# A change to a kernel

A Trainium2 kernel in Tile. Each change is traced through the code before it is run; then its result is given, and at the end why.

## The inputs

From the reference program:

~~~python
D_MODEL = 2048
BATCH = 1
SEQ = 512
DEPTH = 1
CHUNK = 64
CONV_WIDTH = D_MODEL
CONV_K = 3
SSM_WIDTH = D_MODEL // 2
SSM_GROUP = 16
SSM_GROUPS = SSM_WIDTH // SSM_GROUP
SSM_STATE = 64
DT_MIN = 0.001
DT_MAX = 0.1
RMS_EPS = 1e-6
_SIZES = (CONV_WIDTH, CONV_WIDTH, CONV_WIDTH, CONV_WIDTH,
          SSM_WIDTH, SSM_WIDTH,
          D_MODEL, D_MODEL)
N_IN = int(sum(_SIZES))
SPLITS = tuple(int(s) for s in np.cumsum(_SIZES)[:-1])
kernel_name = "hybrid_conv_s5_gated_encoder"
_drawn_inputs = setup_inputs
def setup_inputs(seed: int = 0) -> dict:
    key = jax.random.key(seed)
    ks = jax.random.split(key, 20)
    f32 = jnp.float32
    n = lambda k, shape, s: jax.random.normal(k, shape, f32) * s
    res_scale = 1.0 / math.sqrt(2.0 * DEPTH)
    G, P, c = SSM_GROUPS, SSM_STATE, SSM_GROUP
    a_im_base = math.pi * jnp.arange(P, dtype=f32)
    return {
        "x": n(ks[0], (BATCH, SEQ, D_MODEL), 1.0),
        "norm_g": 1.0 + n(ks[1], (DEPTH, D_MODEL), 0.02),
        "w_in": n(ks[2], (DEPTH, D_MODEL, N_IN), D_MODEL ** -0.5),
        "conv_w": n(ks[3], (DEPTH, CONV_K, CONV_WIDTH), CONV_K ** -0.5),
        "w_out_a": n(ks[4], (DEPTH, CONV_WIDTH, D_MODEL), CONV_WIDTH ** -0.5),
        "a_re": -0.5 + n(ks[5], (DEPTH, G, P), 0.01),
        "a_im": a_im_base + n(ks[6], (DEPTH, G, P), 0.01),
        "log_dt": jax.random.uniform(ks[7], (DEPTH, G), f32,
                                     math.log(DT_MIN), math.log(DT_MAX)),
        "b_re": n(ks[8], (DEPTH, G, P, c), (2.0 * c) ** -0.5),
        "b_im": n(ks[9], (DEPTH, G, P, c), (2.0 * c) ** -0.5),
        "c_re": n(ks[10], (DEPTH, G, c, P), (2.0 * P) ** -0.5),
        "c_im": n(ks[11], (DEPTH, G, c, P), (2.0 * P) ** -0.5),
        "d_skip": n(ks[12], (DEPTH, G, c), 1.0),
        "w_glu": n(ks[13], (DEPTH, SSM_WIDTH, SSM_WIDTH), SSM_WIDTH ** -0.5),
        "b_glu": n(ks[14], (DEPTH, SSM_WIDTH), 0.02),
        "w_out_b": n(ks[15], (DEPTH, SSM_WIDTH, D_MODEL), SSM_WIDTH ** -0.5),
        "w_o": n(ks[16], (DEPTH, D_MODEL, D_MODEL), D_MODEL ** -0.5 * res_scale),
        "final_g": 1.0 + n(ks[17], (D_MODEL,), 0.02),
    }
def setup_inputs(seed=0):
    import zlib
    import numpy as np
    out = dict(_drawn_inputs(seed))
    spreads = {}
    factors = {'norm_g': 5.742,
     'a_re': 64.0,
     'a_im': 64.0,
     'log_dt': 64.0,
     'b_re': 64.0,
     'b_im': 64.0,
     'c_re': 64.0,
     'c_im': 64.0,
     'b_glu': 200.0,
     'final_g': 22.465,
     'd_skip': 4.719,
     'w_glu': 6.535,
     'w_out_b': 4.125}
    for name, (base, spread) in spreads.items():
        noise = np.random.default_rng([zlib.crc32(name.encode()), seed]).standard_normal(out[name].shape)
        drawn = base * np.exp(spread * noise) if base else spread * noise
        out[name] = __import__('jax').numpy.asarray(drawn.astype(out[name].dtype))
    for name, factor in factors.items():
        out[name] = (out[name] * factor).astype(out[name].dtype)
    return out
~~~

## The kernel

This version passes the check below.

~~~python
from contextlib import ExitStack
import numpy as np
import concourse.bass as bass
import concourse.tile as tile
from concourse import mybir
from concourse._compat import with_exitstack
F32 = mybir.dt.float32
F32R = mybir.dt.float32r
I32 = mybir.dt.int32
AF = mybir.ActivationFunctionType
ALU = mybir.AluOpType
ADD, SUB, MUL = ALU.add, ALU.subtract, ALU.mult
P = 128
L = 512
D = 2048
KD = D // P
NG, NP, NC = 64, 64, 16
NQ = NG // 2
NB = 4
QB = NQ // NB
T = 4
NCH = L // T
SLOT = 1024
EPS = 1e-6
MAGIC = 12582912.0
RATE = 1.5
PRATE = 1.0
WARM = 9
class Ctx:
    pass
def _ew(nc):
    v = nc.vector
    def tt(o, a, b, op):
        return v.tensor_tensor(out=o, in0=a, in1=b, op=op)
    def ts(o, a, s1, op0, s2=None, op1=None):
        if op1 is None:
            return v.tensor_scalar(out=o, in0=a, scalar1=s1, scalar2=None, op0=op0)
        return v.tensor_scalar(out=o, in0=a, scalar1=s1, scalar2=s2, op0=op0, op1=op1)
    def stt(o, a, s, b, op0, op1):
        return v.scalar_tensor_tensor(out=o, in0=a, scalar=s, in1=b, op0=op0, op1=op1)
    return tt, ts, stt
def ssm_params(c, par, scratch):
    nc = c.nc
    tt, ts, stt = _ew(nc)
    W = 96
    a_t = c.r4.tile([P, 3, W], F32, tag="r4", name="ssm_par")
    keep = c.r4.tile([P, 14, 2, NQ], F32, tag="r4", name="ssm_keep")
    pw, ap, coef = keep[:, 0:5], keep[:, 5:13], keep[:, 13]
    nc.gpsimd.dma_start(a_t, par)
    views = []
    def new():
        if not views:
            blk = c.r4.tile([P, 10, W], F32, tag="r4", name="ssm_tmp")
            views.extend(blk[:, i, :] for i in range(9, -1, -1))
        return views.pop()
    are, aim, ldt = (a_t[:, i, :] for i in range(3))
    yield
    def exp(x):
        xc, n, t, y, r, z = new(), new(), new(), new(), new(), new()
        ts(xc, x, -150.0, ALU.max, 150.0, ALU.min)
        ts(n, xc, 1.44269504088896341, MUL, MAGIC, ADD)
        ts(n, n, MAGIC, SUB)
        stt(r, n, -0.693359375, xc, MUL, ADD)
        stt(r, n, 2.12194440e-4, r, MUL, ADD)
        yield
        tt(z, r, r, MUL)
        ts(y, r, 1.9875691500e-4, MUL)
        for co in (1.3981999507e-3, 8.3334519073e-3, 4.1665795894e-2, 1.6666665459e-1):
            stt(y, y, co, r, ADD, MUL)
        stt(y, y, 5.0000001201e-1, z, ADD, MUL)
        tt(y, y, r, ADD)
        ts(y, y, 1.0, ADD)
        yield
        for _ in range(2):
            ts(t, n, -127.0, ALU.max, 127.0, ALU.min)
            tt(n, n, t, SUB)
            e = t.bitcast(I32)
            ts(z, t, 127.0, ADD, 8388608.0, MUL)
            nc.vector.tensor_copy(e, z)
            tt(y, y, t, MUL)
        yield
        return y
    def sincos(x):
        n, r, z, t = new(), new(), new(), new()
        s, co, b0, b1 = new(), new(), new(), new()
        ts(n, x, 0.636619772367581343, MUL, MAGIC, ADD)
        ts(n, n, MAGIC, SUB)
        stt(r, n, -1.5703125, x, MUL, ADD)
        stt(r, n, -4.837512969970703125e-4, r, MUL, ADD)
        stt(r, n, -7.54978995489188216e-8, r, MUL, ADD)
        tt(z, r, r, MUL)
        yield
        ts(t, z, -1.9515295891e-4, MUL)
        stt(t, t, 8.3321608736e-3, z, ADD, MUL)
        stt(t, t, -1.6666654611e-1, z, ADD, MUL)
        tt(t, t, r, MUL)
        tt(s, t, r, ADD)
        ts(t, z, 2.443315711809948e-5, MUL)
        stt(t, t, -1.388731625493765e-3, z, ADD, MUL)
        stt(t, t, 4.166664568298827e-2, z, ADD, MUL)
        ts(t, t, -0.5, ADD)
        tt(t, t, z, MUL)
        ts(co, t, 1.0, ADD)
        yield
        ts(t, n, 0.25, MUL, -0.375, ADD)
        ts(t, t, MAGIC, ADD)
        ts(t, t, MAGIC, SUB)
        stt(n, t, -4.0, n, MUL, ADD)
        ts(b1, n, 0.5, MUL, -0.25, ADD)
        ts(b1, b1, MAGIC, ADD)
        ts(b1, b1, MAGIC, SUB)
        stt(b0, b1, -2.0, n, MUL, ADD)
        ts(b1, b1, -2.0, MUL, 1.0, ADD)
        yield
        ts(t, b0, -1.0, MUL, 1.0, ADD)
        sn, cs = r, z
        tt(n, s, b0, MUL)
        tt(sn, s, t, MUL)
        tt(cs, co, t, MUL)
        tt(co, co, b0, MUL)
        tt(sn, sn, co, ADD)
        tt(cs, cs, n, SUB)
        tt(sn, sn, b1, MUL)
        tt(cs, cs, b1, MUL)
        yield
        return sn, cs
    def cmul(o_re, o_im, ar, ai, br, bi, t):
        tt(o_re, ar, br, MUL)
        tt(t, ai, bi, MUL)
        tt(o_re, o_re, t, SUB)
        tt(o_im, ar, bi, MUL)
        tt(t, ai, br, MUL)
        tt(o_im, o_im, t, ADD)
    dt = yield from exp(ldt)
    lre, lim = new(), new()
    tt(lre, are, dt, MUL)
    tt(lim, aim, dt, MUL)
    er = yield from exp(lre)
    sn, cs = yield from sincos(lim)
    p1r, p1i, t = new(), new(), new()
    tt(p1r, er, cs, MUL)
    tt(p1i, er, sn, MUL)
    yield
    d, rc, nr, cfr, cfi = new(), new(), new(), new(), new()
    tt(d, are, are, MUL)
    tt(t, aim, aim, MUL)
    tt(d, d, t, ADD)
    nc.vector.reciprocal(out=rc, in_=d)
    tt(t, d, rc, MUL)
    ts(t, t, -1.0, MUL, 2.0, ADD)
    tt(rc, rc, t, MUL)
    ts(nr, p1r, 1.0, SUB)
    tt(cfr, nr, are, MUL)
    tt(t, p1i, aim, MUL)
    tt(cfr, cfr, t, ADD)
    tt(cfr, cfr, rc, MUL)
    tt(cfi, p1i, are, MUL)
    tt(t, nr, aim, MUL)
    tt(cfi, cfi, t, SUB)
    tt(cfi, cfi, rc, MUL)
    yield
    E = slice(0, NQ)
    nc.vector.memset(pw[:, 0, 0, :], 1.0)
    nc.vector.memset(pw[:, 0, 1, :], 0.0)
    nc.vector.tensor_copy(pw[:, 1, 0, :], p1r[:, E])
    nc.vector.tensor_copy(pw[:, 1, 1, :], p1i[:, E])
    t32 = t[:, E]
    for o, a, b in ((2, 1, 1), (3, 2, 1), (4, 2, 2)):
        cmul(pw[:, o, 0, :], pw[:, o, 1, :], pw[:, a, 0, :], pw[:, a, 1, :],
             pw[:, b, 0, :], pw[:, b, 1, :], t32)
        yield
    nc.vector.tensor_copy(coef[:, 0, :], cfr[:, E])
    nc.vector.tensor_copy(coef[:, 1, :], cfi[:, E])
    nc.vector.tensor_copy(ap[:, 0], pw[:, 4])
    for o, a, b in ((1, 0, 0), (2, 1, 0), (3, 1, 1), (4, 3, 0), (5, 3, 1), (6, 3, 2), (7, 3, 3)):
        cmul(ap[:, o, 0, :], ap[:, o, 1, :], ap[:, a, 0, :], ap[:, a, 1, :],
             ap[:, b, 0, :], ap[:, b, 1, :], t32)
        yield
    H = slice(0, NG)
    S = slice(NQ, W)
    wn = c.r4.tile([P, T, 2, NP], F32, tag="r4", name="ssm_wn")
    nc.vector.tensor_copy(wn[H, T - 1, 0, :], cfr[H, S])
    nc.vector.tensor_copy(wn[H, T - 1, 1, :], cfi[H, S])
    for s in range(T - 2, -1, -1):
        cmul(wn[H, s, 0, :], wn[H, s, 1, :], wn[H, s + 1, 0, :], wn[H, s + 1, 1, :],
             p1r[H, S], p1i[H, S], t[H, S])
        yield
    nc.gpsimd.dma_start(scratch, wn[H])
    c.pw, c.coef, c.ap = pw, coef, ap
    yield
class Block:
    def __init__(self, c, b, uy, scratch, bs_d, be_d, ce_d, d_d, msk):
        self.c, self.b, self.uy, self.scratch = c, b, uy, scratch
        self.bs_d, self.be_d, self.ce_d, self.d_d, self.msk = bs_d, be_d, ce_d, d_d, msk
        self.q0 = b * QB
        self.rows = slice(b * 32, (b + 1) * 32)
    def new(self, shape, name):
        t = self.c.r4.tile(shape, F32, tag="r4", name="ssm_" + name)
        return t
    def front(self):
        c, nc, b, q0, msk = self.c, self.c.nc, self.b, self.q0, self.msk
        tt, ts, stt = _ew(nc)
        u4 = self.u4 = self.new([P, QB, NCH], "u4")
        for s in range(T):
            nc.gpsimd.dma_start(u4[s * 32:(s + 1) * 32], self.uy[self.rows, :, s, :])
        wb = self.new([P, QB, 2, NP], "wb")
        sc = self.scratch.rearrange("(q g) s r p -> s g q (r p)", g=2)
        for s in range(T):
            for g2 in range(2):
                r0 = s * 32 + g2 * 16
                nc.gpsimd.dma_start(
                    wb[r0:r0 + 16].rearrange("c q r p -> c q (r p)"),
                    sc[s, g2, q0:q0 + QB, :].unsqueeze(0).to_broadcast([16, QB, 2 * NP]))
        bs = self.new([P, QB, 2, NP], "bs")
        nc.gpsimd.dma_start(bs, self.bs_d[b])
        smal = self.new([P, QB, 2, 2, NC], "bc")
        nc.gpsimd.dma_start(smal[:, :, 0], self.be_d[b])
        nc.gpsimd.dma_start(smal[:, :, 1], self.ce_d[b])
        yield
        self.F = []
        cr, ci = smal[:, :, 1, 0, :], smal[:, :, 1, 1, :]
        shp = [P, QB, NC]
        ft = self.new([P, QB, 5, NC], "ft")
        for ri in range(2):
            f = self.new([P, QB, 5, NC], "f")
            for tau in range(5):
                pr = c.pw[:, tau, 0, q0:q0 + QB].unsqueeze(2).to_broadcast(shp)
                pi = c.pw[:, tau, 1, q0:q0 + QB].unsqueeze(2).to_broadcast(shp)
                tt(ft[:, :, tau, :], ci, pi if ri == 0 else pr, MUL)
                tt(f[:, :, tau, :], cr, pr if ri == 0 else pi, MUL)
                if tau == 2:
                    yield
            if ri == 0:
                tt(f, f, ft, SUB)
            else:
                fl = f.rearrange("p q t c -> p (q t c)")
                stt(fl, fl, -1.0, ft.rearrange("p q t c -> p (q t c)"), MUL, SUB)
            self.F.append(f)
            yield
        br, bi = smal[:, :, 0, 0, :], smal[:, :, 0, 1, :]
        kr = c.coef[:, 0, q0:q0 + QB].unsqueeze(2).to_broadcast(shp)
        ki = c.coef[:, 1, q0:q0 + QB].unsqueeze(2).to_broadcast(shp)
        self.bb = bb = [self.new([P, QB, T, 2, NC], "bb") for _ in range(2)]
        bt = [ft[:, :, i, :] for i in range(4)]
        tt(bt[0], br, kr, MUL)
        tt(bt[1], bi, ki, MUL)
        tt(bt[2], br, ki, MUL)
        tt(bt[3], bi, kr, MUL)
        tt(bt[0], bt[0], bt[1], SUB)
        tt(bt[2], bt[2], bt[3], ADD)
        for ri in range(2):
            nc.gpsimd.memset(bb[ri], 0.0)
            for g2 in range(2):
                hp = slice(g2 * 64, (g2 + 1) * 64)
                nc.scalar.copy(bb[ri][hp, :, :, g2, :],
                               bt[2 * ri][hp].unsqueeze(2).to_broadcast([64, QB, T, NC]))
        yield
        self.sl = []
        tmp = self.new([P, QB, 2, NP], "t")
        for ri in range(2):
            if ri == 0:
                tt(tmp, wb, bs, MUL)
                tt(tmp[:, :, 0, :], tmp[:, :, 0, :], tmp[:, :, 1, :], SUB)
            else:
                tt(tmp[:, :, 0, :], wb[:, :, 0, :], bs[:, :, 1, :], MUL)
                tt(tmp[:, :, 1, :], wb[:, :, 1, :], bs[:, :, 0, :], MUL)
                tt(tmp[:, :, 0, :], tmp[:, :, 0, :], tmp[:, :, 1, :], ADD)
            yield
            m = self.new([P, QB, 2, NP], "sl")
            for g2 in range(2):
                nc.scalar.activation(m[:, :, g2, :], tmp[:, :, 0, :], AF.Copy, scale=msk[:, g2:g2 + 1])
            self.sl.append(m)
            yield
    def pe1(self):
        c, nc = self.c, self.c.nc
        self.hs = []
        for ri in range(2):
            h = self.new([P, QB, NCH], "h")
            for half in range(2):
                ps = c.psum()
                for i in range(4):
                    q = half * 4 + i
                    nc.tensor.matmul(ps[:, i * NCH:(i + 1) * NCH],
                                     self.sl[ri][:, q].rearrange("p g s -> p (g s)"),
                                     self.u4[:, q, :], start=True, stop=True)
                nc.scalar.copy(h[:, half * 4:half * 4 + 4, :].rearrange("p q k -> p (q k)"), ps)
                yield
            self.hs.append(h)
        kp = self.kp = c.psum()
        for q in range(QB):
            for ri in range(2):
                nc.tensor.matmul(kp[:, q * 64:(q + 1) * 64],
                                 self.bb[ri][:, q].rearrange("p t g c -> p (t g c)"),
                                 self.F[ri][:, q, 0:T].rearrange("p t c -> p (t c)"),
                                 start=ri == 0, stop=ri == 1)
        yield
    def post(self):
        c, nc, msk = self.c, self.c.nc, self.msk
        tt, ts, stt = _ew(nc)
        mi = self.mi = self.new([P, QB, T, 2, NC], "mi")
        nc.gpsimd.memset(mi, 0.0)
        kv = self.kp.rearrange("p (q t c) -> p q t c", t=T, c=NC)
        for s in range(T):
            hp = slice(s * 32, (s + 1) * 32)
            for g2 in range(2):
                ts(mi[hp, :, s:T, g2, :], kv[hp, :, 0:T - s, :], msk[hp, g2:g2 + 1], MUL)
            if s % 2:
                yield
        self.el = []
        for ri in range(2):
            e = self.new([P, QB, T, 2, NC], "el")
            nc.gpsimd.memset(e, 0.0)
            for g2 in range(2):
                hp = slice(g2 * 64, (g2 + 1) * 64)
                nc.scalar.copy(e[hp, :, :, g2, :], self.F[ri][hp, :, 1:5, :])
            self.el.append(e)
        yield
    def scan(self):
        c, nc, q0 = self.c, self.c.nc, self.q0
        tt, ts, stt = _ew(nc)
        NBK, BK = 16, 8
        hr, hi = (h.rearrange("p q (b i) -> p q b i", i=BK) for h in self.hs)
        tmp2 = self.new([P, 2, 4, QB * NBK], "t2")
        def apow(n, ri):
            return c.ap[:, n, ri, q0:q0 + QB]
        def step(k, n, dst, src, Ar, Ai):
            t = [tmp2[:, k % 2, j, 0:n] for j in range(4)]
            if n > QB:
                t = [v.rearrange("p (q b) -> p q b", q=QB) for v in t]
            (pr, pi), (dr, di) = src, dst
            tt(t[0], pr, Ar, MUL)
            tt(t[1], pi, Ai, MUL)
            tt(t[2], pr, Ai, MUL)
            tt(t[3], pi, Ar, MUL)
            tt(t[0], t[0], t[1], SUB)
            tt(t[2], t[2], t[3], ADD)
            tt(dr, dr, t[0], ADD)
            tt(di, di, t[2], ADD)
        shp = [P, QB, NBK]
        Ar, Ai = (apow(0, r).unsqueeze(2).to_broadcast(shp) for r in range(2))
        for i in range(1, BK):
            step(i, QB * NBK, (hr[:, :, :, i], hi[:, :, :, i]),
                 (hr[:, :, :, i - 1], hi[:, :, :, i - 1]), Ar, Ai)
            yield
        for k in range(1, NBK):
            step(k, QB, (hr[:, :, k, BK - 1], hi[:, :, k, BK - 1]),
                 (hr[:, :, k - 1, BK - 1], hi[:, :, k - 1, BK - 1]),
                 apow(BK - 1, 0), apow(BK - 1, 1))
            if k % 2 == 0:
                yield
        shp = [P, QB, NBK - 1]
        src = (hr[:, :, 0:NBK - 1, BK - 1], hi[:, :, 0:NBK - 1, BK - 1])
        for i in range(BK - 1):
            step(i, QB * (NBK - 1), (hr[:, :, 1:, i], hi[:, :, 1:, i]), src,
                 apow(i, 0).unsqueeze(2).to_broadcast(shp), apow(i, 1).unsqueeze(2).to_broadcast(shp))
            yield
    def pe2(self):
        c, nc, u4 = self.c, self.c.nc, self.u4
        tt, ts, stt = _ew(nc)
        ysb = self.new([P, QB, NCH], "y")
        for half in range(2):
            ps = c.psum()
            for i in range(4):
                q = half * 4 + i
                o = ps[:, i * NCH:(i + 1) * NCH]
                nc.tensor.matmul(o, self.mi[:, q].rearrange("p t g c -> p (t g c)"), u4[:, q, :],
                                 start=True, stop=False)
                for ri in range(2):
                    nc.tensor.matmul(o[:, 1:NCH], self.el[ri][:, q].rearrange("p t g c -> p (t g c)"),
                                     self.hs[ri][:, q, 0:NCH - 1], start=False, stop=ri == 1)
            for i in range(4):
                q = half * 4 + i
                stt(ysb[:, q, :], u4[:, q, :], self.d_d[:, self.q0 + q:self.q0 + q + 1],
                    ps[:, i * NCH:(i + 1) * NCH], MUL, ADD)
            yield
        for t_ in range(T):
            nc.gpsimd.dma_start(self.uy[self.rows, :, t_, :], ysb[t_ * 32:(t_ + 1) * 32])
        yield
def ssm_blocks(blocks):
    n = len(blocks)
    yield from blocks[0].front()
    for i, k in enumerate(blocks):
        yield from k.pe1()
        if i:
            yield from blocks[i - 1].pe2()
        yield from k.post()
        if i + 1 < n:
            yield from blocks[i + 1].front()
        yield from k.scan()
    for _ in range(4):
        yield
    yield from blocks[-1].pe2()
class WStream:
    def __init__(self, c, ahead):
        self.c, self.ahead = c, ahead
        self.todo, self.ready = [], []
    def add(self, src, resident=False):
        self.todo.append((src, resident))
    def load(self, first=None):
        if not self.todo:
            return
        c = self.c
        nc = c.nc
        src, resident = self.todo.pop(0)
        n = src.shape[1] * src.shape[2] if len(src.shape) == 3 else src.shape[1]
        flat = src.rearrange("p a b -> p (a b)") if len(src.shape) == 3 else src
        raw = c.wp.tile([P, SLOT], F32, tag="raw", bufs=2, name="w_raw")
        if resident:
            hi = c.r4.tile([P, SLOT], F32R, tag="r4", name="w_hi_r")
            lo = c.r4.tile([P, SLOT], F32R, tag="r4", name="w_lo_r")
        else:
            hi = c.wp.tile([P, SLOT], F32R, tag="hi", bufs=3, name="w_hi")
            lo = c.wp.tile([P, SLOT], F32R, tag="lo", bufs=3, name="w_lo")
        cuts = [0, 256, n] if first else [0, n]
        for a, b in zip(cuts, cuts[1:]):
            nc.sync.dma_start(raw[:, a:b], flat[:, a:b])
        if first:
            first()
        for a, b in zip(cuts, cuts[1:]):
            nc.scalar.copy(hi[:, a:b], raw[:, a:b])
            nc.vector.tensor_tensor(out=lo[:, a:b], in0=raw[:, a:b], in1=hi.bitcast(F32)[:, a:b], op=SUB)
        self.ready.append((hi, lo))
    def get(self):
        while len(self.ready) <= self.ahead and self.todo:
            self.load()
        return self.ready.pop(0)
@with_exitstack
def hybrid_kernel(ctx: ExitStack, tc: tile.TileContext, xT, x, cvec, fg, wu, wu7, wabc,
                  wgz, wgb, wga, wo, par, bs_d, be_d, ce_d, out):
    nc = tc.nc
    tt, ts, stt = _ew(nc)
    act = nc.scalar
    c = Ctx()
    c.nc = nc
    c.cst = ctx.enter_context(tc.tile_pool(name="cst", bufs=1))
    c.wp = ctx.enter_context(tc.tile_pool(name="wp", bufs=2))
    tp = ctx.enter_context(tc.tile_pool(name="tp", bufs=5))
    psp = ctx.enter_context(tc.tile_pool(name="ps", bufs=8, space=bass.MemoryType.PSUM))
    drp = ctx.enter_context(tc.tile_pool(name="dr", bufs=1, space=bass.MemoryType.DRAM))
    c.r4 = ctx.enter_context(tc.tile_pool(name="r4", bufs=36))
    uyp = tc.tile_pool(name="uyp", bufs=1)
    uyp_ctx = uyp.__enter__()
    def psum():
        t = psp.tile([P, L], F32, tag="ps", name="ps")
        return t
    c.psum = psum
    def tmp():
        t = tp.tile([P, L], F32, tag="tmp", name="tmp")
        return t
    def pair():
        t = c.r4.tile([P, 2, L], F32R, tag="r4", name="pair")
        return t
    def split(dst, src):
        act.copy(dst[:, 0], src)
        tt(dst[:, 1], src, dst[:, 0].bitcast(F32), SUB)
    W, W2 = WStream(c, 2), WStream(c, 0)
    for k in range(KD):
        W.add(wu[k])
    for h in range(2):
        W.add(wu7[h])
    for j in range(KD):
        for i in range(4):
            for h in range(2):
                W.add(wabc[j, i, h])
    for m in range(8):
        for h in range(2):
            W.add(wgz[m, 1 + h])
    for m in range(8):
        W.add(wgz[m, 0])
    for j in range(KD):
        for h in range(3):
            W.add(wgb[j, h])
    for j in range(KD):
        for h in range(4):
            W.add(wga[j, h])
    for n4 in range(4):
        for h in range(8):
            (W2 if n4 == 3 and h < 6 else W).add(wo[n4, h], resident=n4 == 3 and h < 6)
    cv_t = c.cst.tile([P, 106], F32, name="cvec_t")
    ng, cw = cv_t[:, 0:16], cv_t[:, 16:64].rearrange("p (k t) -> p k t", t=3)
    bgl, dsk, msk = cv_t[:, 64:72], cv_t[:, 72:104], cv_t[:, 104:106]
    nc.scalar.dma_start(cv_t, cvec)
    ones = c.cst.tile([P, P], F32, name="ones")
    nc.vector.memset(ones, 1.0)
    bgl0 = c.cst.tile([P, 1], F32, name="bgl0")
    nc.vector.memset(bgl0, 0.0)
    warm = c.cst.tile([P, 1], F32, name="warm")
    act.activation(warm, bgl0, AF.Tanh)
    wps = psum()
    for i in range(WARM):
        nc.tensor.matmul(wps[:, :P], ones, ones, start=True, stop=True)
    bgh = c.cst.tile([P, 8], F32, name="bgh")
    ts(bgh, bgl, 0.5, MUL)
    cvp = c.cst.tile([P, L + 2], F32, name="cvp")
    nc.vector.memset(cvp[:, 0:2], 0.0)
    scratch = drp.tile([NG, T, 2, NP], F32, name="ssm_scr")
    yag_d = [drp.tile([P, L], F32, name=f"yag{j}") for j in range(KD)]
    uy = uyp_ctx.tile([P, 8, T, NCH], F32, name="uy")
    bg = []
    owed = [0.0]
    def step(n=1.0):
        owed[0] += n
        while owed[0] >= 1.0:
            owed[0] -= 1.0
            while bg:
                try:
                    next(bg[0])
                    break
                except StopIteration:
                    bg.pop(0)
    def gemm(ps, acts, first=True, last=True, steps=0.0):
        hi, lo = W.get()
        hi, lo = (w.rearrange("p (k n) -> p k n", n=P) for w in (hi, lo))
        for k in range(8):
            a = acts[k]
            nc.tensor.matmul(ps, hi[:, k], a[:, 0], start=first and k == 0, stop=False)
            nc.tensor.matmul(ps, hi[:, k], a[:, 1], start=False, stop=False)
            nc.tensor.matmul(ps, lo[:, k], a[:, 0], start=False, stop=last and k == 7)
        step(steps)
    xs = []
    def load_x(k):
        if k % 2 == 0:
            xt = c.r4.tile([P, 2, L], F32, tag="r4", name="xt")
            xs.extend([xt[:, 0], xt[:, 1]])
        nc.sync.dma_start(xs[k], xT[:, k])
    ss = c.r4.tile([P, 2, L], F32, tag="r4", name="ss")
    rstd = ss[:, 1]
    ss = ss[:, 0]
    def square(k):
        if k == 0:
            act.activation(ss, xs[0], AF.Square)
        else:
            t = tmp()
            act.activation(t, xs[k], AF.Square)
            tt(ss, ss, t, ADD)
    hp = []
    def norm():
        ps = psum()
        nc.tensor.matmul(ps, ones, ss, start=True, stop=True)
        v, r, t = tmp(), tmp(), tmp()
        ts(v, ps, 1.0 / D, MUL, EPS, ADD)
        act.activation(t, v, AF.Sqrt)
        nc.vector.reciprocal(out=r, in_=t)
        yield
        tt(t, r, r, MUL)
        tt(t, t, v, MUL)
        ts(t, t, -0.5, MUL, 1.5, ADD)
        tt(rstd, r, t, MUL)
        yield
        for k in range(KD):
            t = tmp()
            stt(t, xs[k], ng[:, k:k + 1], rstd, MUL, MUL)
            h = pair()
            split(h, t)
            hp.append(h)
            yield
    pu = [psum() for _ in range(7)]
    bg.append(ssm_params(c, par, scratch))
    nrm = norm()
    xgs = []
    def scale_x(k):
        if k < KD:
            xg = pair()
            if k == 0:
                ts(xg[:, 0], xs[k], ng[:, k:k + 1], MUL)
            else:
                act.activation(xg[:, 0], xs[k], AF.Copy, scale=ng[:, k:k + 1])
            stt(xg[:, 1], xs[k], ng[:, k:k + 1], xg[:, 0].bitcast(F32), MUL, SUB)
            xgs.append(xg)
    load_x(0)
    W.load(first=lambda: scale_x(0))
    load_x(1)
    load_x(2)
    for k in range(KD):
        for i in range(2 * k + 3, min(2 * k + 5, KD)):
            load_x(i)
        xg = xgs.pop(0)
        hi, lo = W.get()
        for i in ((1, 2) if k == 0 else (k + 2,)):
            scale_x(i)
        for m in range(7):
            cs = slice(m * P, (m + 1) * P)
            nc.tensor.matmul(pu[m], hi[:, cs], xg[:, 0], start=k == 0, stop=False)
            nc.tensor.matmul(pu[m], hi[:, cs], xg[:, 1], start=False, stop=False)
            nc.tensor.matmul(pu[m], lo[:, cs], xg[:, 0], start=False, stop=k == KD - 1)
        for i in range(2 * k, min(2 * k + 2, KD)):
            square(i)
        if k >= 8:
            for _ in range(2):
                next(nrm, None)
        elif k >= 2:
            step(PRATE)
    for _ in nrm:
        pass
    for m in range(7):
        tt(uy[:, m], pu[m].rearrange("p (k s) -> p s k", s=T),
           rstd.rearrange("p (k s) -> p s k", s=T), MUL)
    ps = psum()
    gemm(ps, hp[:8], last=False)
    gemm(ps, hp[8:], first=False)
    act.copy(uy[:, 7], ps.rearrange("p (k s) -> p s k", s=T))
    yg = []
    def gelu(m):
        y = uy[:, m].rearrange("p s k -> p k s")
        t, u = tmp(), tmp()
        t3, u3 = (v.rearrange("p (k s) -> p k s", s=T) for v in (t, u))
        act.activation(t3, y, AF.Square)
        ts(t, t, 0.044715, MUL, 1.0, ADD)
        tt(t3, t3, y, MUL)
        yield
        act.activation(u, t, AF.Tanh, scale=0.7978845608028654)
        stt(t3, u3, 1.0, y, ADD, MUL)
        g = pair()
        split(g, t)
        yg.append(g)
        yield
    bg.append(ssm_blocks([Block(c, b, uy, scratch, bs_d, be_d, ce_d, dsk, msk) for b in range(NB)]))
    for m in range(8):
        bg.append(gelu(m))
    for j in range(KD):
        for i in range(4):
            ps = psum()
            gemm(ps, hp[:8], last=False, steps=RATE)
            gemm(ps, hp[8:], first=False, steps=RATE)
            if i == 0:
                cg = tmp()
                act.copy(cg, ps)
            elif i == 1:
                tt(cvp[:, 2:], ps, cg, MUL)
                cc = tmp()
                ts(cc, cvp[:, 0:L], cw[:, j, 0:1], MUL)
                stt(cc, cvp[:, 1:L + 1], cw[:, j, 1:2], cc, MUL, ADD)
                stt(cc, cvp[:, 2:L + 2], cw[:, j, 2:3], cc, MUL, ADD)
            elif i == 2:
                th = tmp()
                act.activation(th, ps, AF.Tanh, scale=0.5)
                stt(th, th, 1.0, ps, ADD, MUL)
                tt(cc, cc, th, MUL)
            else:
                ya = tmp()
                tt(ya, ps, cc, MUL)
                nc.gpsimd.dma_start(yag_d[j], ya)
    zb = []
    for m in range(8):
        ps = psum()
        gemm(ps, hp[:8], last=False, steps=RATE)
        gemm(ps, hp[8:], first=False, steps=RATE)
        if m % 2 == 0:
            zt = c.r4.tile([P, 2, L], F32, tag="r4", name="zb")
        tz = tmp()
        act.activation(tz, ps, AF.Tanh, scale=0.5)
        stt(zt[:, m % 2], tz, 1.0, ps, ADD, MUL)
        zb.append(zt[:, m % 2])
    while bg:
        step()
    yb = []
    for m in range(8):
        ps = psum()
        gemm(ps, yg)
        th, g = tmp(), tmp()
        act.activation(th, ps, AF.Tanh, scale=0.25, bias=bgh[:, m:m + 1])
        tt(g, yg[m][:, 0].bitcast(F32), yg[m][:, 1].bitcast(F32), ADD)
        stt(g, th, 1.0, g, ADD, MUL)
        tt(g, g, zb[m], MUL)
        b = pair()
        split(b, g)
        yb.append(b)
    uyp.__exit__(None, None, None)
    r4b = ctx.enter_context(tc.tile_pool(name="r4b", bufs=4))
    yap = []
    yraw = []
    def fetch():
        if len(yraw) < KD:
            t = tmp()
            nc.gpsimd.dma_start(t, yag_d[len(yraw)])
            yraw.append(t)
    def reload():
        k = len(yap)
        fetch()
        t = yraw[k]
        if k < 4:
            p = r4b.tile([P, 2, L], F32R, tag="r4", name="pair_b")
        else:
            p = pair()
        split(p, t)
        yap.append(p)
    tb = []
    for j in range(KD):
        ps = psum()
        gemm(ps, hp[:8], last=False)
        gemm(ps, hp[8:], first=False)
        th = tmp()
        act.activation(th, ps, AF.Tanh, scale=0.5)
        ps = psum()
        gemm(ps, yb)
        if j % 2 == 0:
            tbt = c.r4.tile([P, 2, L], F32, tag="r4", name="tb")
        stt(tbt[:, j % 2], th, 1.0, ps, ADD, MUL)
        tb.append(tbt[:, j % 2])
        if j == 7:
            fetch()
        elif j >= 8:
            reload()
    for j in range(KD):
        ps = psum()
        gemm(ps, hp[:8], last=False)
        gemm(ps, hp[8:], first=False)
        th = tmp()
        act.activation(th, ps, AF.Tanh, scale=0.5)
        while len(yap) < KD:
            reload()
        ps = psum()
        gemm(ps, yap[:8], last=False)
        gemm(ps, yap[8:], first=False)
        stt(th, th, 1.0, ps, ADD, MUL)
        stt(tb[j], tb[j], 0.25, th, MUL, ADD)
    mp = []
    for k in range(KD):
        p = pair()
        split(p, tb[k])
        mp.append(p)
    fgt = [r4b.tile([P, 1024], F32, tag="r4", name="fg") for _ in range(2)]
    for i in range(2):
        nc.gpsimd.dma_start(fgt[i], fg[:, i * 1024:(i + 1) * 1024].to_broadcast([P, 1024]))
    ot = []
    for t in range(4):
        for i in range(2):
            o = c.r4.tile([P, 1024], F32, tag="r4", name="o")
            nc.gpsimd.dma_start(o, x[t * P:(t + 1) * P, i * 1024:(i + 1) * 1024])
            ot.append(o)
    def omm(ps, t, w, kk, first, last, c0=0, c1=L):
        hi, lo = (v.rearrange("p (k n) -> p k n", n=L) for v in w)
        for k2 in range(2):
            a = mp[kk * 2 + k2]
            cs = slice(t * P, (t + 1) * P)
            nc.tensor.matmul(ps, a[:, 0, cs], hi[:, k2, c0:c1], start=first and k2 == 0, stop=False)
            nc.tensor.matmul(ps, a[:, 0, cs], lo[:, k2, c0:c1], start=False, stop=False)
            nc.tensor.matmul(ps, a[:, 1, cs], hi[:, k2, c0:c1], start=False, stop=last and k2 == 1)
    st = c.cst.tile([P, 4, 8], F32, name="st")
    def chunk(t, n4, a=0, b=L):
        return ot[t * 2 + n4 // 2][:, (n4 % 2) * L + a:(n4 % 2) * L + b]
    def gain(n4, a=0, b=L):
        return fgt[n4 // 2][:, (n4 % 2) * L + a:(n4 % 2) * L + b]
    def evac(ps, t, n4, i, a=0, b=L):
        o = chunk(t, n4, a, b)
        stt(o, ps, 0.25, o, MUL, ADD)
        sq = tmp()
        act.activation(sq[:, :b - a], o, AF.Square, accum_out=st[:, t, i:i + 1])
    def add_up(t, i, scale, bias):
        v = st[:, t, 5:6]
        tt(v, st[:, t, 0:1], st[:, t, 1:2], ADD)
        for n in range(2, i):
            tt(v, v, st[:, t, n:n + 1], ADD)
        ts(v, v, scale, MUL, bias, ADD)
    for n4 in range(3):
        pss = [psum() for _ in range(4)]
        for kk in range(8):
            w = W.get()
            for t in range(4):
                omm(pss[t], t, w, kk, kk == 0, kk == 7)
            if n4 == 1 and kk >= 4 or n4 == 2 and kk % 3 == 1:
                W2.load()
        for t in range(4):
            evac(pss[t], t, n4, n4)
    wl = []
    for t in range(4):
        parts = [(0, L)] if t < 3 else [(0, L // 2), (L // 2, L)]
        for n, (a, b) in enumerate(parts):
            ps = psum()[:, :b - a]
            for kk in range(8):
                if t == 0:
                    wl.append(W2.get() if kk < 6 else W.get())
                omm(ps, t, wl[kk], kk, kk == 0, kk == 7, a, b)
            if n == len(parts) - 1:
                add_up(t, 3 + n, 1.0 / D, EPS)
                for i in range(3):
                    tt(chunk(t, i), chunk(t, i), gain(i), MUL)
                if a:
                    tt(chunk(t, 3, 0, a), chunk(t, 3, 0, a), gain(3, 0, a), MUL)
            evac(ps, t, 3, 3 + n, a, b)
        last = st[:, t, 2 + len(parts):3 + len(parts)]
        v, r, s = (st[:, t, i:i + 1] for i in (5, 6, 7))
        stt(v, last, 1.0 / D, v, MUL, ADD)
        act.activation(s, v, AF.Sqrt)
        nc.vector.reciprocal(out=r, in_=s)
        stt(s, r, r, v, MUL, MUL)
        ts(s, s, -0.5, MUL, 1.5, ADD)
        tt(r, r, s, MUL)
        rows = out[t * P:(t + 1) * P]
        act.activation(chunk(t, 2), chunk(t, 2), AF.Copy, scale=r)
        for i in range(2):
            ts(chunk(t, i), chunk(t, i), r, MUL)
            nc.sync.dma_start(rows[:, i * L:(i + 1) * L], chunk(t, i))
        nc.scalar.dma_start(rows[:, 2 * L:3 * L], chunk(t, 2))
        stt(chunk(t, 3, a, b), chunk(t, 3, a, b), r, gain(3, a, b), MUL, MUL)
        if a:
            ts(chunk(t, 3, 0, a), chunk(t, 3, 0, a), r, MUL)
        nc.sync.dma_start(rows[:, 3 * L:], chunk(t, 3))
def _layout(inp):
    f = np.ascontiguousarray
    g = {k: np.asarray(v, dtype=np.float32) for k, v in inp.items()}
    x = g["x"].reshape(L, D)
    w_in = g["w_in"][0]
    uch = np.array([i4 * 256 + m * 32 + r for m in range(8) for i4 in range(4) for r in range(32)])
    def halves(w):
        K, N = w.shape
        return w.reshape(K // 1024, 8, P, N // P, P).transpose(3, 0, 2, 1, 4)
    v, bg, cg, za, u, zb, ga, gb = np.split(w_in, [2048, 4096, 6144, 8192, 9216, 10240, 12288], axis=1)
    u, zb = u[:, uch], zb[:, uch]
    wu = u.reshape(KD, P, 1024)[:, :, :896]
    wu7 = halves(u[:, 896:])[0]
    wabc = np.stack([halves(w) for w in (cg, v, za, bg)], axis=1)
    wgz = np.concatenate([halves(g["w_glu"][0][uch][:, uch]), halves(zb)], axis=1)
    wgb = np.concatenate([halves(gb), halves(g["w_out_b"][0][uch])], axis=1)
    wga = np.concatenate([halves(ga), halves(g["w_out_a"][0])], axis=1)
    wo = g["w_o"][0].reshape(8, 2, P, 4, L).transpose(3, 0, 2, 1, 4)
    xT = x.T.reshape(KD, P, L).transpose(1, 0, 2)
    def states(a):
        return a.reshape(NQ, 2, NP).transpose(1, 2, 0).reshape(P, NQ)
    ldt = np.broadcast_to(g["log_dt"][0][:, None], (NG, NP))
    par = np.stack([np.concatenate([states(a), np.concatenate([a, a], 0)], 1)
                    for a in (g["a_re"][0], g["a_im"][0], ldt)], 1)
    b6 = np.stack([g["b_re"][0], g["b_im"][0]], 0).reshape(2, NB, QB, 2, NP, NC)
    bs = np.broadcast_to(b6.transpose(1, 3, 5, 2, 0, 4)[:, None],
                         (NB, T, 2, NC, QB, 2, NP)).reshape(NB, P, QB, 2, NP)
    be = b6.transpose(1, 3, 4, 2, 0, 5).reshape(NB, P, QB, 2, NC)
    c6 = np.stack([g["c_re"][0], g["c_im"][0]], 0).reshape(2, NB, QB, 2, NC, NP)
    ce = c6.transpose(1, 3, 5, 2, 0, 4).reshape(NB, P, QB, 2, NC)
    cvec = np.zeros((P, 106), np.float32)
    cvec[:, 0:16] = g["norm_g"][0].reshape(KD, P).T
    cvec[:, 16:64] = g["conv_w"][0].reshape(3, KD, P).transpose(2, 1, 0).reshape(P, 48)
    cvec[:, 64:72] = g["b_glu"][0][uch].reshape(8, P).T
    cvec[:, 72:104] = np.tile(g["d_skip"][0].reshape(NQ, 2, NC).transpose(1, 2, 0).reshape(32, NQ), (T, 1))
    for r in range(P):
        cvec[r, 104 + (r // NC) % 2] = 1.0
    return {
        "xT": f(xT), "x": f(x), "cvec": cvec, "fg": f(g["final_g"].reshape(1, D)),
        "wu": f(wu), "wu7": f(wu7), "wabc": f(wabc), "wgz": f(wgz), "wgb": f(wgb),
        "wga": f(wga), "wo": f(wo), "par": f(par), "bs": f(bs), "be": f(be), "ce": f(ce),
    }
_INS = ["xT", "x", "cvec", "fg", "wu", "wu7", "wabc", "wgz", "wgb", "wga", "wo",
        "par", "bs", "be", "ce"]
def kernel(**inputs):
    import concourse.bacc as _bacc
    from concourse.bass_utils import run_bass_kernel_spmd as _run
    nc = _bacc.Bacc("TRN2", target_bir_lowering=False, num_devices=1)
    lay = _layout(inputs)
    arrays, args = {}, []
    for name in _INS:
        a = lay[name]
        arrays[f"in_{name}_dram"] = a
        args.append(nc.dram_tensor(f"in_{name}_dram", a.shape, mybir.dt.from_np(a.dtype),
                                   kind="ExternalInput").ap())
    args.append(nc.dram_tensor("out_0_dram", (L, D), F32, kind="ExternalOutput").ap())
    with tile.TileContext(nc) as tc:
        hybrid_kernel(tc, *args)
    r = _run(nc, [arrays], core_ids=[0])
    return np.asarray(r.results[0]["out_0_dram"]).reshape(1, L, D)
~~~

## The check

Each version is built for the chip and then run in the instruction-level simulator with its race detector on. The run must end, and the outputs must be finite and agree with the reference within bounds. A version can fail by a data race, a semaphore race, a deadlock, NaN or inf, wrong values, a read of memory that it has not written, or a refusal by the build. The simulator fills memory that was never written with NaN and refuses most reads of bytes that still belong to an earlier tile. Tile gives a tile its slot at its first write; tiles of one tag take their slots in the order in which the code first writes them, while other ready work may be reordered; a deadlock over slots is found when the kernel is built.

## Change 1, to the kernel above

~~~diff
--- before.py
+++ after.py
@@ -409,8 +409,8 @@
             hi = c.r4.tile([P, SLOT], F32R, tag="r4", name="w_hi_r")
             lo = c.r4.tile([P, SLOT], F32R, tag="r4", name="w_lo_r")
         else:
-            hi = c.wp.tile([P, SLOT], F32R, tag="hi", bufs=3, name="w_hi")
-            lo = c.wp.tile([P, SLOT], F32R, tag="lo", bufs=3, name="w_lo")
+            hi = c.wp.tile([P, SLOT], F32R, tag="hi", bufs=4, name="w_hi")
+            lo = c.wp.tile([P, SLOT], F32R, tag="lo", bufs=4, name="w_lo")
         cuts = [0, 256, n] if first else [0, n]
         for a, b in zip(cuts, cuts[1:]):
             nc.sync.dma_start(raw[:, a:b], flat[:, a:b])
@@ -418,7 +418,11 @@
             first()
         for a, b in zip(cuts, cuts[1:]):
             nc.scalar.copy(hi[:, a:b], raw[:, a:b])
-            nc.vector.tensor_tensor(out=lo[:, a:b], in0=raw[:, a:b], in1=hi.bitcast(F32)[:, a:b], op=SUB)
+            if first or resident:
+                nc.vector.tensor_tensor(out=lo[:, a:b], in0=raw[:, a:b], in1=hi.bitcast(F32)[:, a:b], op=SUB)
+            else:
+                nc.scalar.mul(lo[:, a:b], hi.bitcast(F32)[:, a:b], -1.0)
+                nc.gpsimd.dma_start(lo[:, a:b], flat[:, a:b], accum_op=ADD)
         self.ready.append((hi, lo))
     def get(self):
         while len(self.ready) <= self.ahead and self.todo:
@@ -437,7 +441,7 @@
     tp = ctx.enter_context(tc.tile_pool(name="tp", bufs=5))
     psp = ctx.enter_context(tc.tile_pool(name="ps", bufs=8, space=bass.MemoryType.PSUM))
     drp = ctx.enter_context(tc.tile_pool(name="dr", bufs=1, space=bass.MemoryType.DRAM))
-    c.r4 = ctx.enter_context(tc.tile_pool(name="r4", bufs=36))
+    c.r4 = ctx.enter_context(tc.tile_pool(name="r4", bufs=34))
     uyp = tc.tile_pool(name="uyp", bufs=1)
     uyp_ctx = uyp.__enter__()
     def psum():
@@ -453,7 +457,7 @@
     def split(dst, src):
         act.copy(dst[:, 0], src)
         tt(dst[:, 1], src, dst[:, 0].bitcast(F32), SUB)
-    W, W2 = WStream(c, 2), WStream(c, 0)
+    W, W2 = WStream(c, 3), WStream(c, 0)
     for k in range(KD):
         W.add(wu[k])
     for h in range(2):
~~~

### Trace

1. The diff, hunk by hunk.
 - `bufs=3` becomes `bufs=4` for tags `hi` and `lo` in pool `wp`: one more 4096-byte slot each per partition.
 - In `load`, the non-first, non-resident path writes `lo` as `nc.scalar.mul(lo, hi, -1.0)` and then a GpSimd DMA from `flat` with `accum_op=ADD`. The VectorE subtraction stays for first and resident loads.
 - Pool `r4` goes from 36 to 34 slots.
 - `WStream(c, 2)` becomes `WStream(c, 3)` for `W`.

2. Space. An `r4` slot is sized by its largest tile: `[P, SLOT]` is 1024*4 = 4096 bytes, `pair` is 2*512*4 = 4096, `wb` is 8*2*64*4 = 4096, and `keep` is 14*2*32*4 = 3584. Two slots fewer give back 8192 bytes, while one more `hi` and one more `lo` take 8192. The total is unchanged.

3. Do the weight slots suit an ahead of 3? The first trip starts with one loaded tile; `while len(self.ready) <= self.ahead` loads three more, and four are ready. One is popped, leaving three plus the current one: four tiles in four slots. At the next `get`, the load takes a slot whose last reader is a matmul already emitted by the previous trip. A middle trip repeats this. At the end, `wl` keeps two `W` tiles (h = 6 and 7 of n4 = 3) when `todo` is empty, so no further load wants a slot. That balance holds.

4. Is the new `lo` arithmetic right? `mul` writes -hi over `a:b`, then the DMA adds `flat`, giving raw - hi, the same value as `op=SUB` up to the rounding to F32R. For `wu` tiles n = 896 and only `[0:896]` is read (seven column blocks of 128). The DMA reads DRAM input that nothing writes. Each destination element is named once.

5. Is the DMA legal and ordered? The Trainium skill ties accumulate, and cast during DMA, to the GpSimd-issued path, which is used here. It also warns that an accumulate must not be in flight beside another access of the same bytes. Here the other accesses are the `mul` before and the matmuls after, all on one tile, and Tile draws these dependencies and waits. Whether the builder takes an F32 source into an F32R destination together with an accumulate is not decided by a printed line; the path supports both features separately.

6. Do 34 `r4` slots suffice early on? During `norm`, the holders are xt 8, ss 1, hp growing to 16, a few `xg`, and the SSM parameter tiles. The `xg` tiles retire as the pairs are made, and no certain excess is visible. In the `yb` loop: hp 16, yg 8, four `zb` tiles, and yb growing to 8. Because `zb` tiles retire every two trips, m = 0 holds 16+8+4+1 = 29 and m = 7 holds at most 16+8+1+8 = 33. That fits in 34.

7. First `KD` loop (`tb`). hp 16 and yb 8 stay live, since every trip calls `gemm(ps, hp[...])` and `gemm(ps, yb)`. A `tb` tile appears on each even j. `reload` runs from j = 8: k = 0..3 go to `r4b`, k = 4..7 go to `r4` at j = 12..15. At j = 12: 16+8+7+1 = 32. At j = 13: 33. At j = 14 the eighth `tb` tile makes 34. The `yap` pair of j = 14 is number 35, and that of j = 15 is number 36. Is this already a deadlock? Both can wait: the j = 15 gemms need only hp and yb, and no `tb` tile is requested at j = 15. After the last yb gemm, eight slots come free. This place therefore closes, at the cost of delay.

8. Second `KD` loop, j = 0. `while len(yap) < KD: reload()` brings `yap` to 16, of which four are in `r4b` and twelve in `r4`. Still live:
 - hp: 16. `gemm(ps, hp[:8], last=False)` runs in every trip up to j = 15.
 - tb: 8 tiles, updated by `stt(tb[j], tb[j], 0.25, th, MUL, ADD)` and read again by `split(p, tb[k])` after the loop.
 - yap: 12, read by every trip's `gemm(ps, yap[8:], first=False)`.
 The sum is 16+8+12 = 36 against 34. In code order, the fifteenth and sixteenth `yap` pairs find no slot.

9. Can reordering free two slots? Nothing of `tb` frees before the loop ends, and no `yap` pair frees before j = 15. An hp pair frees only when the hp gemms of j = 15 have run. Could those run ahead of the stalled j = 0 `yap[8:]` gemm? Each stalled gemm holds its PSUM tile and its `hi`/`lo` weights. `psp` has 8 banks and each trip's `yap` tile would stay open; the weight slots are 4, and each stalled trip pins one `hi` and one `lo`. After four stalled trips no weight tile can be placed, so the hp gemms of trips past the fourth have no weights. Trip 15 is unreachable. The wait is circular: yap 14 and 15 wait for hp to end, hp waits for weight slots, the weight slots wait for the gemm that reads yap 14 and 15.

10. Remaining place, the output GEMM. mp 16, ot 8, and six resident loads of `w_hi_r` and `w_lo_r`, 12 tiles. `W2.load()` runs at n4 = 1, kk 4..7 (four) and at n4 = 2, kk = 1 and 4 (two; kk = 7 finds an empty list). That is 16+8+12 = 36 again. The mp pairs are needed until the last t and the `ot` chunks each until its own t, and t = 0 needs all six resident pairs before it finishes. This is a second shortage of two, met later.

11. Weighing. The slot arithmetic is neutral in bytes but not in count: 36 was the exact live need in two phases. The step 8 shortage comes first and holds on every schedule. The F32R accumulate is a lesser doubt. The forecast is a deadlock over `r4` slots, found when the kernel is built.

Verdict before the run: it deadlocks (chance of passing: 4 in 100).

### Result

The version deadlocked.

~~~text
DeadlockException: Deadlock detected!
Tile fg_11669 (needed by I-11671, InstDMACopy from kernel.py::728) is waiting for a slot of tag 'r4' of pool 'r4b' (bufs=4); all of that tag's slots are held by pair_b_8776, pair_b_8879, pair_b_8983, pair_b_9086.
Tile pair_9600 (needed by I-9601, InstTensorCopy from kernel.py::458) is waiting for a slot of tag 'r4' of pool 'r4' (bufs=34); all of that tag's slots are held by pair_591, pair_596, pair_632, pair_637, pair_673, pair_678, pair_714, pair_719, pair_755, pair_760, pair_793, pair_798, pair_831, pair_836, pair_841, pair_846, pair_9190, pair_9293, pair_9397, pair_9500, pair_9570, pair_9575, pair_9580, pair_9585, pair_9590, pair_9595, tb_7982, tb_8179, tb_8376, tb_8573, tb_8772, tb_8979, tb_9186, tb_9393.
Tile tmp_9994 (needed by I-9995, InstActivation from kernel.py::713) is waiting for a slot of tag 'tmp' (without tag= or offset=, a tile's tag is its name) of pool 'tp' (bufs=5); all of that tag's slots are held by tmp_9566, tmp_9593, tmp_9598, tmp_9734, tmp_9864.
Tile w_hi_9964 (needed by I-9967, InstTensorCopy from kernel.py::420) is waiting for a slot of tag 'hi' of pool 'wp' (bufs=4); all of that tag's slots are held by w_hi_9505, w_hi_9673, w_hi_9803, w_hi_9933.
Tile w_raw_10028 (needed by I-10031, InstDMACopy from kernel.py::416) is waiting for a slot of tag 'raw' of pool 'wp' (bufs=2); all of that tag's slots are held by w_raw_9963, w_raw_9997.
If the tiles on a line above must be live at the same time, raise bufs= for their tag or give some of them another tag.
  line 859, in kernel: with tile.TileContext(nc) as tc:
~~~

## Trying a fix

Steps 8 and 9 found it. `pair_9600` waits on `r4` (bufs=34), whose holders are 16 hp pairs, eight `tb` tiles and ten `yap` pairs; two more `yap` pairs are needed. `w_hi_9964` shows all four `hi` slots pinned. The repair must supply 36 slots in unchanged space, which also closes step 10.

~~~diff
--- before.py
+++ after.py
@@ -405,5 +405,5 @@
         n = src.shape[1] * src.shape[2] if len(src.shape) == 3 else src.shape[1]
         flat = src.rearrange("p a b -> p (a b)") if len(src.shape) == 3 else src
-        raw = c.wp.tile([P, SLOT], F32, tag="raw", bufs=2, name="w_raw")
+        raw = c.wp.tile([P, SLOT], F32, tag="raw", bufs=1, name="w_raw")
         if resident:
             hi = c.r4.tile([P, SLOT], F32R, tag="r4", name="w_hi_r")
@@ -411,5 +411,5 @@
         else:
             hi = c.wp.tile([P, SLOT], F32R, tag="hi", bufs=4, name="w_hi")
-            lo = c.wp.tile([P, SLOT], F32R, tag="lo", bufs=4, name="w_lo")
+            lo = c.wp.tile([P, SLOT], F32R, tag="lo", bufs=3, name="w_lo")
         cuts = [0, 256, n] if first else [0, n]
         for a, b in zip(cuts, cuts[1:]):
@@ -442,5 +442,5 @@
     psp = ctx.enter_context(tc.tile_pool(name="ps", bufs=8, space=bass.MemoryType.PSUM))
     drp = ctx.enter_context(tc.tile_pool(name="dr", bufs=1, space=bass.MemoryType.DRAM))
-    c.r4 = ctx.enter_context(tc.tile_pool(name="r4", bufs=34))
+    c.r4 = ctx.enter_context(tc.tile_pool(name="r4", bufs=36))
     uyp = tc.tile_pool(name="uyp", bufs=1)
     uyp_ctx = uyp.__enter__()
~~~

Both phases that need 36 slots get them. One `raw` and one `lo` slot pay 8192 bytes, so the total equals that of the passing kernel. `raw` frees after the copy to `hi`, or after the subtraction on first and resident loads. The fourth `lo` waits for the current gemm, which needs no later weight, so no cycle forms. The unproven part is the accumulating DMA into F32R, hidden so far by the deadlock. Chance of passing: 77 in 100.

The patched version passed the check.

The run confirms that 36 `r4` slots close the deadlock, and that the accumulate into F32R is accepted and passes; the patched version was not run on a chip. It is a cure. It gives up the second `raw` slot, so a load no longer overlaps the last use of the block before it, and the fourth `lo`, so a full lookahead of 3 exists for `hi` alone. Neither cut was tested alone.

## Why change 1 failed

A slot of a tag comes back only after the last use of its tile, so a pool must hold every tile that one phase keeps live, whatever the byte total. Here `gemm(ps, hp[:8], last=False)` in each trip and `split(p, tb[k])` after the loop keep the older tiles live. Before the change, `bufs=36` met that need exactly, with no slot to spare.

On a chip. The build stops while the instructions are being ordered, so no program exists and nothing reaches a chip.

The trace in hindsight. Steps 8 and 9 decided it.

One detail of step 8 is false: it has all twelve `yap` pairs in `r4` read by `gemm(ps, yap[8:], first=False)`, but k = 4 to 7 are read by `gemm(ps, yap[:8], last=False)`. That line also runs in every trip, so the count of 36 stands. Step 9 names PSUM and the weight slots as limits; the message shows that the five `tmp` slots had run out too.

The patched version settles step 5's doubt: the build takes the accumulate into F32R. Step 3's balance of four tiles in four slots no longer describes `lo`, which has three; the fourth `lo` then waits for the current gemm, and the run shows no deadlock from it. Step 10's second shortage was not reached at 34; 36 slots cover it.

To carry over. When a change lowers `bufs` of a shared tag, add up the tiles of that tag that must be live together in every phase, because an equal byte total elsewhere does not replace a missing slot.
